# A change to a kernel

A Trainium2 kernel in Tile. Each change is traced through the code before it is run; then its result is given, and at the end why.

## The inputs

From the reference program:

~~~python
D_MODEL = 1024
BATCH = 1
SEQ = 2048
DEPTH = 1
HEAD_DIM = 64
A_HEADS = 6
A_WIDTH = A_HEADS * HEAD_DIM
GMLP_CHUNK = 128
POOL_WINDOWS = (2, 4, 8, 16)
B_GROUPS = len(POOL_WINDOWS)
B_GROUP_DIM = 64
B_WIDTH = B_GROUPS * B_GROUP_DIM
DILATED_CONFIGS = ((128, 1), (512, 4), (2048, 16))
C_HEADS_PER_GROUP = 2
C_GROUPS = len(DILATED_CONFIGS)
C_HEADS = C_GROUPS * C_HEADS_PER_GROUP
C_WIDTH = C_HEADS * HEAD_DIM
C_OUT_WIDTH = C_HEADS_PER_GROUP * HEAD_DIM
MIX_WIDTH = A_WIDTH + B_WIDTH + C_WIDTH
IN_WIDTH = 2 * A_WIDTH + B_WIDTH + 3 * C_WIDTH
OUT_WIDTH = A_WIDTH + B_WIDTH + C_OUT_WIDTH
N_BUCKETS = 32
MAX_DISTANCE = 1024
MEM_LEN = 256
X_HEADS = 4
X_HEAD_DIM = D_MODEL // X_HEADS
D_FF = 128 * ((8 * D_MODEL // 3 + 127) // 128)
CONV_WIDTH = 3
EPS = 1e-6
NEG_INF = -1e30
kernel_name = "hybrid_gmlp_pool_dilated_encoder"
~~~

The reference program's inputs, by name, type and shape:

~~~text
x: float32 [1, 2048, 1024]
mem: float32 [1, 256, 1024]
rel_table: float32 [32, 6]
mem_norm_g: float32 [1024]
norm_mix_g: float32 [1, 1024]
w_in: float32 [1, 1024, 2176]
b_in: float32 [1, 2176]
gmlp_v_g: float32 [1, 6, 64]
gmlp_w_s: float32 [1, 6, 128, 128]
gmlp_b_s: float32 [1, 6, 128]
pool_w: float32 [1, 4, 64, 64]
pool_b: float32 [1, 4, 64]
pool_scale: float32 [1, 256]
w_out: float32 [1, 768, 1024]
b_out: float32 [1, 1024]
norm_mem_g: float32 [1, 1024]
xattn_w_q: float32 [1, 1024, 1024]
xattn_w_kv: float32 [1, 1024, 2048]
xattn_w_o: float32 [1, 1024, 1024]
xattn_b_o: float32 [1, 1024]
norm_ffn_g: float32 [1, 1024]
ffn_w_up: float32 [1, 1024, 5632]
ffn_b_up: float32 [1, 5632]
ffn_conv_w: float32 [1, 3, 5632]
ffn_conv_b: float32 [1, 5632]
ffn_w_down: float32 [1, 2816, 1024]
ffn_b_down: float32 [1, 1024]
final_norm_g: float32 [1024]
~~~

## The kernel

This version passes the check below. Parts that the changes do not touch are left out, as marked.

~~~python
import math
from contextlib import ExitStack
import numpy as np
import concourse.bass as bass
import concourse.tile as tile
from concourse import mybir
from concourse.masks import make_identity
F32 = mybir.dt.float32
F32R = mybir.dt.float32r
I32 = mybir.dt.int32
AF = mybir.ActivationFunctionType
ALU = mybir.AluOpType
AX = mybir.AxisListType
PSUM = bass.MemoryType.PSUM
DRAM = bass.MemoryType.DRAM
P = 128
S = 2048
D = 1024
KD = D // P
NS = S // P
FF = 2816
NF = FF // P
EPS = 1e-6
WARM = 12
PT = ((2, 3, 4, 5, 6, 7), (0, 1, 2, 3, 4, 5, 6, 7), (1, 3, 5))
class Ctx:
    def __init__(self, tc, const):
        self.tc, self.nc = tc, tc.nc
        self.ident = const.tile([P, P], F32, name="ident")
        make_identity(self.nc, self.ident)
        self.ones = const.tile([P, P], F32, name="ones")
        self.nc.vector.memset(self.ones, 1.0)
        self.nc.scalar.activation(self.ones, self.ones, AF.Copy)
        with tc.tile_pool(name="warm", bufs=1, space=PSUM) as pw:
            pt = pw.tile([P, P], F32, name="pt")
            for _ in range(WARM):
                self.nc.tensor.matmul(pt, self.ones, self.ones, start=True, stop=True)
        self.r3 = const.tile([P, NS], F32, name="r3")
    def pools(self, es):
        def pool(name, bufs, **k):
            if k.get("space") != DRAM:
                k["reuse_waits"] = "tile"
            return es.enter_context(self.tc.tile_pool(name=name, bufs=bufs, **k))
        return pool
    def rsqrt(self, pool, ss, n, width, tag):
        nc = self.nc
        v = pool.tile([P, n], F32, name="rs_v", tag="rs_v" + tag)
        y = pool.tile([P, n], F32, name="rs_y", tag="rs_y" + tag)
        c = pool.tile([P, n], F32, name="rs_c", tag="rs_c" + tag)
# ... lines 50 to 52 left out
        for _ in range(3):
# ... lines 54 to 57 left out
    def rows_of(self, pool, psum, sq, n, out, scale):
        nc = self.nc
        pt = psum.tile([P, 2 * n], F32, name="pr", tag="pt")
        for j in range(n):
            nc.tensor.matmul(pt[:, 2 * j:2 * j + 2], sq[:, j * P:(j + 1) * P], self.ones[:, :2], start=True, stop=True)
        ss = pool.tile([P, n], F32, name="ssx", tag="ssx")
        nc.vector.tensor_copy(ss, pt.rearrange("p (n t) -> p n t", t=2)[:, :, 0])
        r = self.rsqrt(pool, ss, n, D, "x")
        nc.vector.tensor_scalar(out, r, scale, None, op0=ALU.mult)
    def spread(self, pool, pt, r):
        nc = self.nc
        for j in range(r.shape[1]):
            dg = pool.tile([P, P], F32, name="diag", tag="diag", bufs=2)
            nc.vector.tensor_scalar(dg, self.ident, r[:, j:j + 1], 1.0, op0=ALU.mult, op1=ALU.mult)
            nc.tensor.matmul(pt[:, j * P:(j + 1) * P], self.ones, dg, start=True, stop=True)
    def split_w(self, pool, src, hi_tag, name, n, hi_eng="pool", lo_eng="dve"):
        nc = self.nc
        hi = pool.tile([P, n], F32R, name=name + "h", tag=hi_tag + "h")
        lo = pool.tile([P, n], F32R, name=name + "l", tag=hi_tag + "l")
        if hi_eng == "pool":
            nc.gpsimd.tensor_scalar(hi, src, 1.0, 1.0, op0=ALU.mult, op1=ALU.mult)
        else:
            nc.scalar.activation(hi, src, AF.Copy)
        eng = nc.vector if lo_eng == "dve" else nc.gpsimd
        eng.tensor_tensor(lo, src, hi.bitcast(F32), op=ALU.subtract)
        return hi, lo
    def turn(self, out, src, rows=range(4)):
        pre = (slice(None),) * (len(src.shape) - 2)
        for a in rows:
            for b in range(4):
                ra, rb = slice(32 * a, 32 * a + 32), slice(32 * b, 32 * b + 32)
                self.nc.vector.transpose(out[(rb, *pre, ra)], src[(ra, *pre, rb)])
    def mm3(self, out, a, b, start, stop):
        mm = self.nc.tensor.matmul
        mm(out, a[0], b[0], start=start, stop=False)
        mm(out, a[0], b[1], start=False, stop=False)
        mm(out, a[1], b[0], start=False, stop=stop)
def ffn(cx, x2, w_up, b_up, conv, w_down, b_down, gn, g_fin, out):
    tc, nc = cx.tc, cx.nc
    H = S // 2
    with ExitStack() as es:
# ... lines 99 to 113 left out
        vec = cx.late.tile([P, 5, 2 * NF], F32, name="vec")
        nc.sync.dma_start(vec[:, 0:1], b_up)
        nc.sync.dma_start(vec[:, 1:5], conv)
        gk = cx.late.tile([P, 3, KD], F32, name="gk")
        for i, t in enumerate((gn, b_down, g_fin)):
            nc.sync.dma_start(gk[:, i], t)
        eps = one.tile([P, 1], F32, name="eps")
        nc.gpsimd.memset(eps, EPS)
        carry = one.tile([P, 2 * NF, 4], F32, name="carry")
        cols = {0: [(0, 342), (342, 342), (684, 342)], 1: [(1026, 342), (1368, 340), (1708, 340)]}
        last = [None]
        def load_w(pl, tag, src):
            st = stp.tile([P, D], F32, name="st", tag="st")
            last[0] = nc.sync.dma_start(st, src)
            return cx.split_w(pl, st, tag, tag, D)
        def prep_cols(ti, start, n):
            if start < H:
                rb = cx.rb[:, start:start + n]
            else:
                s0, s1 = start // P, (start + n + P - 1) // P
                rt = xq.tile([P, 342], F32, name="rt", tag="x", bufs=4)
                pt = pst.tile([P, 512], F32, name="pt", tag="pt")
# ... lines 136 to 138 left out
            hi = hp.tile([P, KD, 342], F32R, name="hth", tag=f"ht{ti}h")
            lo = hp.tile([P, KD, 342], F32R, name="htl", tag=f"ht{ti}l")
            for k in range(KD):
                pl, tag = (tp, "t") if start >= H and k % 2 else (xq, "x")
                xt = pl.tile([P, 342], F32, name="xt", tag=tag)
# ... lines 144 to 149 left out
        def up_tile(half, f, hts):
            wups.append(wups.pop(0))
            wh, wl = load_w(wups[-1], "wu", w_up[f])
            u = up.tile([P, H + 4], F32, name="u", tag="u")
# ... lines 154 to 159 left out
            for i, (c0, n) in enumerate(cols[half]):
# ... lines 161 to 163 left out
                pu = psu.tile([P, 512], F32, name="pu", tag="pu")
# ... lines 165 to 172 left out
            for i in range(2):
                b = i * 512
                t = tp.tile([P, 512], F32, name="t", tag="t")
# ... lines 176 to 181 left out
        def act_tile(half, f, hts, pl=actp, tag="a"):
# ... lines 183 to 186 left out
            ah = pl.tile([P, H], F32R, name="ah", tag=tag + "h")
            al = pl.tile([P, H], F32R, name="al", tag=tag + "l")
# ... lines 189 to 194 left out
        def down(acc, acts, wds, order):
            for d, c0, n in order:
                dl = slice(d * P, (d + 1) * P)
                sl = slice(c0, c0 + n)
                pd = psd.tile([P, 512], F32, name="pd", tag="pd")
                for j, (a, w) in enumerate(zip(acts, wds)):
                    cx.mm3(pd[:, :n], (w[0][:, dl], w[1][:, dl]), (a[0][:, sl], a[1][:, sl]), j == 0, j == len(acts) - 1)
                nc.vector.tensor_tensor(acc[:, d, sl], acc[:, d, sl], pd[:, :n], op=ALU.add)
        def load_acc(half):
            acc = accp.tile([P, KD, H], F32, name="acc", tag="acc")
            for d in range(KD):
                nc.sync.dma_start(acc[:, d], x2[d * P:(d + 1) * P, half * H:(half + 1) * H])
                nc.scalar.activation(acc[:, d], acc[:, d], AF.Identity, bias=gk[:, 1, d:d + 1])
            return acc
        def final(half, acc, c0, n, pool_tiles):
            cs = slice(c0, c0 + n)
            def work():
                if n <= 256:
                    return xq.tile([P, 256], F32, name="fw", tag="x")[:, :n]
                return tp.tile([P, 512], F32, name="fw", tag="t")[:, :n]
            apart = n <= 256
            sq = tp.tile([P, 512], F32, name="sq", tag="sq", bufs=1)[:, :n]
# ... lines 217 to 222 left out
            pr = pst.tile([P, 512], F32, name="pr", tag="pt")
# ... lines 224 to 229 left out
            r = sm.tile([P, m], F32, name="fr", tag="fr")
            v = sm.tile([P, m], F32, name="fv", tag="fv")
# ... lines 232 to 237 left out
            rb = (psu if half else pst).tile([P, 512], F32, name="rb", tag="pu" if half else "pt")[:, :n]
# ... lines 239 to 254 left out
        for half in range(2):
# ... lines 256 to 276 left out
            else:
                for t, (c0, n) in enumerate(((0, 512), (512, 256), (768, 256))):
                    down(acc, *pend, [(d, c0, n) for d in range(KD)])
                    final(half, acc, c0, n, PT[t])
DIL = (1, 4, 16)
WB = 384
SB = 2
ZB = 7
def mix_in(cx, x_t, gn, w_t, b_t, w_a, b_a, v_g, w_s, b_s, rel, onehot, mrow, tt, pw, pb, psc, edge, invw, zt, yt):
    tc, nc = cx.tc, cx.nc
    AH = 6
    AW = 384
    with ExitStack() as es:
# ... lines 290 to 295 left out
        wtp = pool("a_wt", 2)
        evp = pool("a_ev", 2)
        sm = pool("a_s", 2)
        pp = pool("a_pp", 1)
        stp = pool("a_st", 2)
        pst = pool("a_pst", 2, space=PSUM, side="right")
        ps = pool("a_ps", 5, space=PSUM)
        psp = pool("a_psp", 1, space=PSUM)
        dr = pool("a_dr", 1, space=DRAM)
        gk = one.tile([P, KD], F32, name="gk")
        nc.sync.dma_start(gk, gn)
        def load_w(pl, tag, src, n=D, **k):
            st = stp.tile([P, D], F32, name="st", tag="st")
            nc.sync.dma_start(st[:, :n], src)
            return cx.split_w(pl, st[:, :n], tag, tag, n, **k)
        def load_x(c):
            cs = slice(c * 512, (c + 1) * 512)
            xs = hp.tile([P, KD, 512], F32, name="xs", tag="hth") if c == 0 else None
            hi = hp.tile([P, KD, 512], F32R, name="hth", tag="hth")
            lo = hp.tile([P, KD, 512], F32R, name="htl", tag="htl")
            for k in range(KD):
                xt = xp.tile([P, 512], F32, name="xt", tag="xt") if c else xs[:, k]
                nc.sync.dma_start(xt, x_t[k * P:(k + 1) * P, cs])
                nc.scalar.activation(hi[:, k], xt, AF.Copy, scale=gk[:, k:k + 1])
                nc.vector.scalar_tensor_tensor(lo[:, k], xt, gk[:, k:k + 1], hi[:, k].bitcast(F32),
                                               op0=ALU.mult, op1=ALU.subtract)
                if c:
                    add_square(k, xt)
            return (hi, lo), xs
        sq = sqp.tile([P, 512], F32, name="sq")
        def add_square(k, xt):
            if k == 0:
                nc.scalar.activation(sq, xt, AF.Square)
            else:
                nc.scalar.activation(xt, xt, AF.Square)
                nc.gpsimd.tensor_tensor(sq, sq, xt, op=ALU.add)
        def stats():
            r = sm.tile([P, 4], F32, name="r4", tag="r4")
            cx.rows_of(sm, pst, sq, 4, r, 1.0)
            pt = pst.tile([P, 512], F32, name="pt", tag="pt")
            cx.spread(sm, pt, r)
            rb = hp.tile([P, 512], F32, name="rb", tag="rb")
            nc.scalar.activation(rb, pt, AF.Copy)
            return r, rb
        def t_block(b, ht, w=None):
            wh, wl = w or load_w(wtp, "wt", w_t[b])
            pz = ps.tile([P, 512], F32, name="pz", tag="pz")
            for k in range(KD):
                sl = slice(k * P, (k + 1) * P)
                cx.mm3(pz, (wh[:, sl], wl[:, sl]), (ht[0][:, k], ht[1][:, k]), k == 0, k == KD - 1)
            return pz
        def t_out(c, b, pz, rb):
            d = DIL[(b - 2) % 3] if b >= 2 else 1
            n = 512 // d
            zr = evp.tile([P, 512], F32, name="zr", tag="zr")
            nc.vector.tensor_tensor(zr, pz, rb, op=ALU.mult)
            z = evp.tile([P, d, n], F32, name="zt", tag="zt")
            nc.scalar.activation(z, zr.rearrange("p (l r) -> p r l", r=d), AF.Identity, bias=bt[:, b:b + 1])
            nc.scalar.dma_start(zt[b].rearrange("p (r l) -> p r l", r=d)[:, :, c * n:(c + 1) * n], z)
        def za(c, ht, r):
            u = vp.tile([P, 4, AH, 64], F32, name="u", tag="u")
            v = vp.tile([P, 4, AH, 64], F32, name="v", tag="v")
            for j in range(4):
                for i, t in ((1, v), (0, u)):
                    pz = ps.tile([P, 512], F32, name="pz", tag="pz")
                    for k in range(KD):
                        sl = slice(j * P, (j + 1) * P)
                        cx.mm3(pz[:, :AW], (ht[0][:, k, sl], ht[1][:, k, sl]),
                               tuple(w[:, k % 2, :] for w in wa[i][k // 2]), k == 0, k == KD - 1)
                    tj = t[:, j].rearrange("p h e -> p (h e)")
                    nc.vector.scalar_tensor_tensor(tj, pz[:, :AW], r[:, j:j + 1], ba[:, i * AW:(i + 1) * AW],
                                                   op0=ALU.mult, op1=ALU.add)
                    nc.scalar.activation(tj, tj, AF.Gelu_apprx_tanh)
            sq = vp.tile([P, 4, AH, 64], F32, name="vsq", tag="vl")
            nc.scalar.activation(sq, v, AF.Square)
            ss = sm.tile([P, 4, AH], F32, name="vss", tag="vss")
            nc.vector.tensor_reduce(ss, sq, axis=AX.X, op=ALU.add)
            r = cx.rsqrt(sm, ss.rearrange("p n h -> p (n h)"), 4 * AH, 64, "v")
            r4 = r.rearrange("p (n h) -> p n h", n=4)
            nc.vector.tensor_tensor(v, v, r4.unsqueeze(3).to_broadcast([P, 4, AH, 64]), op=ALU.mult)
            nc.vector.tensor_tensor(v, v, vg.rearrange("p (h e) -> p h e", h=AH).unsqueeze(1)
                                    .to_broadcast([P, 4, AH, 64]), op=ALU.mult)
            vh = vp.tile([P, 4, AH, 64], F32R, name="vh", tag="vh")
            vl = vp.tile([P, 4, AH, 64], F32R, name="vl", tag="vl")
            nc.scalar.activation(vh, v, AF.Copy)
            nc.vector.tensor_tensor(vl, v, vh.bitcast(F32), op=ALU.subtract)
            return u, vh, vl
        def gate(c, u, vh, vl):
            for h in range(AH):
                pg = pst.tile([P, 512], F32, name="pt", tag="pt")
                p4 = pg[:, :256].rearrange("p (n e) -> p n e", n=4)
                sl = slice(h * P, (h + 1) * P)
                cx.mm3(p4, (ws[0][:, sl], ws[1][:, sl]), (vh[:, :, h], vl[:, :, h]), True, True)
                nc.vector.scalar_tensor_tensor(u[:, :, h], p4, bs[:, h:h + 1], u[:, :, h], op0=ALU.add, op1=ALU.mult)
            y = vp.tile([P, 3, 512], F32, name="yt", tag="v")
            def turn(i):
                cx.turn(y.rearrange("p i (j s) -> p j i s", j=4),
                        u.rearrange("p j h e -> p j (h e)").rearrange("p j (i c) -> p j i c", i=3), (i,))
                if i == 3:
                    for i in range(3):
                        nc.scalar.dma_start(yt[i][:, c * 512:(c + 1) * 512], y[:, i])
            return turn
        def pool_params(i):
            bw = pp.tile([P, P], F32, name="bw", tag="bw")
            nc.gpsimd.memset(bw, 0.0)
            for a in range(2):
                nc.sync.dma_start(bw[a * 64:(a + 1) * 64, a * 64:(a + 1) * 64], pw[2 * i + a])
            w = cx.split_w(pp, bw, f"pw{i}", f"pw{i}", P)
            vec = pp.tile([P, 20], F32, name=f"pvec{i}")
            nc.sync.dma_start(vec[:, 0:1], pb[:, i:i + 1])
            nc.sync.dma_start(vec[:, 1:2], psc[:, i:i + 1])
            nc.sync.dma_start(vec[:, 2:3], invw[:, i:i + 1])
            nc.sync.dma_start(vec[:, 4:20], edge[:, i, :])
            return w, vec
        PN, M = 256, 8
        def pooling(i, c):
# ... lines 412 to 414 left out
            z = pp.tile([P, n], F32, name="z", tag="pz")
# ... lines 416 to 423 left out
            for step in range(2 + 2 * i):
# ... lines 425 to 427 left out
                dst = pp.tile([P, n], F32, name=f"s{step % 2}", tag=f"ps{step % 2}")
# ... lines 429 to 441 left out
        def pooled(c, parts):
            pt = psp.tile([P, 512], F32, name="pp", tag="pp")
            c0 = c * PN
            for i, hl in enumerate(parts):
                cx.mm3(pt[:, i * PN:(i + 1) * PN], pparams[i][0], hl, True, True)
            for i, hl in enumerate(parts):
                vec = pparams[i][1]
                yo = pp.tile([P, PN], F32, name="yo", tag=f"ps{i}")
                nc.vector.tensor_scalar(yo, pt[:, i * PN:(i + 1) * PN], vec[:, 0:1], vec[:, 1:2], op0=ALU.add, op1=ALU.mult)
                nc.scalar.dma_start(yt[3 + i][:, c0:c0 + PN], yo)
        wa = [[], []]
        def load_wa(i, q):
            wa[i].append(tuple(t.rearrange("p (k c) -> p k c", k=2)
                               for t in load_w(one, f"wa{i}{q}", w_a[i, :, q * 768:(q + 1) * 768], 768)))
        def bias_rows():
            rt = sm.tile([32, 6], F32, name="rt", bufs=1)
            nc.sync.dma_start(rt, rel)
            for g in range(3):
                oh = evp.tile([32, WB], F32, name="oh", tag="zt")
                nc.sync.dma_start(oh, onehot[g])
                pr = pst.tile([2, WB], F32, name="pr", tag="pt")
                nc.tensor.matmul(pr, rt[:, 2 * g:2 * g + 2], oh, start=True, stop=True)
                mr = evp.tile([2, WB], F32, name="mr", tag="zt")
                nc.sync.dma_start(mr, mrow.to_broadcast([2, WB]))
                nc.vector.tensor_tensor(mr, pr, mr, op=ALU.add)
                rd = dr.tile([2, WB], F32, name=f"rd{g}")
                nc.scalar.dma_start(rd, mr)
                for a in range(2):
                    nc.scalar.dma_start(tt[g, a, :P * WB].rearrange("(q w) -> q w", w=WB),
                                        rd[a:a + 1, :].to_broadcast([P, WB]))
        def load_gmlp():
            ba = one.tile([P, 2 * AW], F32, name="ba")
            nc.sync.dma_start(ba, b_a.to_broadcast([P, 2 * AW]))
            for i in (1, 0):
                for q in range(4):
                    load_wa(i, q)
            vg = one.tile([P, AW], F32, name="vg")
            nc.sync.dma_start(vg, v_g.to_broadcast([P, AW]))
            bs = one.tile([P, AH], F32, name="bs")
            nc.sync.dma_start(bs, b_s)
            return ba, vg, bs, load_w(one, "ws", w_s, AH * P)
        todo, ready, held, turns = [], [], [], []
        w0 = load_w(wtp, "wt", w_t[0])
        ht, xs = load_x(0)
        bt = pp.tile([P, 11], F32, name="bt")
        nc.sync.dma_start(bt, b_t)
        st = None
        for c in range(4):
            g = nxt = None
            for b, blk in enumerate((0, 1, 4, 7, 10, 3, 6, 9, 2, 5, 8)):
                if b == (ZB if c == 0 else 0):
                    if c == 0:
                        ba, vg, bs, ws = load_gmlp()
                    g = za(c, ht, st[0])
                pz = t_block(blk, ht, w0 if c == b == 0 else None)
                held.append((c, blk, pz))
                if c == 0 and b == SB:
                    for k in range(KD):
                        add_square(k, xs[:, k])
                    st = stats()
                if st:
                    for a in held:
                        t_out(*a, st[1])
                    held = []
                if b == 4 and c < 3:
                    nxt = load_x(c + 1)
                if b == (ZB + 2 if c == 0 else 2):
                    f = gate(c, *g)
                    turns = [(f, i) for i in range(4)]
                for _ in range(2 if c == 0 else 1):
                    if turns:
                        f, i = turns.pop(0)
                        f(i)
# ... lines 515 to 529 left out
            if nxt:
                ht, _ = nxt
                st = stats()
MJ = 1
UJ = (3, 3, 1)
KV_AT = (1, 1, 1, 1, 0, 1, 1, 1, 1, 0, 0, 0)
def mixer(cx, zt, yt, tt, mem, mem_t, gm, w_kv, w_qt, w_o, gx, a_d, vo_d, open_proj):
    tc, nc = cx.tc, cx.nc
    with ExitStack() as es:
        ek = ExitStack()
        pool = cx.pools(ek)
        st = pool("m_st", 3, side="right")
        kwp = pool("m_kw", 3, side="right")
        memp = pool("m_mem", 1, side="right")
# ... lines 544 to 546 left out
        stg = pool("m_stg", 1)
# ... lines 548 to 555 left out
        dr = pool("m_dr", 1, space=DRAM)
        psl = pool("m_psl", 2, space=PSUM)
        psp = pool("m_psp", 2, space=PSUM)
        pso = pool("m_pso", 2, space=PSUM)
        og = {g: dr.tile([S, 132], F32, name=f"og{g}") for g in (1, 2)}
        def mask_tiles(g):
            one_kt = DIL[g] == 16
            W, off = (P, 192) if one_kt else (2 * P, 128)
            mid = midp.tile([P, 2, 256], F32, name="mid", tag="mid")
# ... lines 565 to 570 left out
            if not one_kt:
                for i, sl in ((0, slice(0, 64)), (2, slice(192, 256))):
                    m = one.tile([P, 2, 256], F32, name="mk", tag=f"mk{i}")
# ... lines 574 to 577 left out
        def unit(g, u, masks):
            d = DIL[g]
            L = S // d
            pad = 0 if d == 16 else 64
            n = 512 + 2 * pad
            c0 = 512 * u
            z0 = pad if (g == 1 or u == 0) else 0
            z1 = n - pad if (g == 1 or u == 3) else n
            def stage(b, pd, dup, tag):
                w = 512 + 2 * pd
                y0, y1 = (z0, z1) if pd else (0, w)
                t = stg.tile([P, 2 if dup else 1, w], F32, name="stage", tag=tag)
                for lo, hi in ((0, y0), (y1, w)):
                    if lo < hi:
                        nc.vector.memset(t[:, :, lo:hi], 0.0)
                cs = slice(c0 - pd + y0, c0 - pd + y1)
                if dup:
                    for i in range(2):
                        nc.sync.dma_start(t[i * 64:(i + 1) * 64, :, y0:y1],
                                          zt[b, :, cs].rearrange("(a e) c -> e a c", a=2))
                else:
                    nc.sync.dma_start(t[:, 0, y0:y1], zt[b, :, cs])
                return t
            s = stage(5 + g, pad, True, "sk")
            kh = un[u % 2].tile([P, 2, n], F32R, name="kh", tag="kh")
            kl = un[u % 2].tile([P, 2, n], F32R, name="kl", tag="kl")
            nc.scalar.activation(kh, s, AF.Copy)
            nc.vector.tensor_tensor(kl, s, kh.bitcast(F32), op=ALU.subtract)
            s = stage(2 + g, 0, True, "sq")
            q = un[u % 2].tile([P, 2, 512], F32R, name="q", tag="q")
            nc.scalar.activation(q, s, AF.Copy, scale=0.125)
            nc.vector.scalar_tensor_tensor(q[64:P], s[64:P], 0.125, q[64:P].bitcast(F32),
                                           op0=ALU.mult, op1=ALU.subtract)
            s = stage(8 + g, pad, False, "sv")
            nt = n // P
            v = un[u % 2].tile([P, nt, 2, 2, 64], F32R, name="v", tag="v")
            for i0 in range(0, nt, 4):
                m = min(4, nt - i0)
                pt = psp.tile([P, 4, P], F32, name="pv", tag="pt")
                for i in range(m):
                    nc.tensor.transpose(pt[:, i], s[:, 0, (i0 + i) * P:(i0 + i + 1) * P], cx.ident)
                vh, vl = (v[:, i0:i0 + m, :, j] for j in range(2))
                p4 = pt[:, :m].rearrange("p t (a e) -> p t a e", a=2)
                nc.scalar.activation(vh, p4, AF.Copy)
                nc.vector.tensor_tensor(vl, p4, vh.bitcast(F32), op=ALU.subtract)
            def block(i, oe):
                pl = psl.tile([P, 2, 256], F32, name="pl", tag="pl")
                if g == 2:
                    parts = [(slice((2 * i + j) * P, (2 * i + j + 1) * P),) * 2 + (slice(j * P, (j + 1) * P), j)
                             for j in range(2)]
                    mk = masks[1]
                else:
                    parts = [(slice(i * P, (i + 1) * P), slice(i * P, (i + 2) * P), slice(0, 256), 0)]
                    first, last = (i == 0, i == 3) if g == 1 else (u == 0 and i == 0, u == 3 and i == 3)
                    mk = masks[0 if first else 2 if last else 1]
                for a in range(2):
                    for qs, ks, ws, _ in parts:
                        nc.tensor.matmul(pl[:, a, ws], q[:, a, qs], kh[:, a, ks], start=True, stop=False)
                        nc.tensor.matmul(pl[:, a, ws], q[:, a, qs], kl[:, a, ks], start=False, stop=True)
                lg = lgp.tile([P, 2, 256], F32, name="lg", tag="lg")
                for a in range(2):
                    for _, _, ws, j in parts:
                        nc.vector.tensor_tensor_reduce(out=lg[:, a, ws], in0=pl[:, a, ws], in1=mk[:, a, ws], scale=-1.0,
                                                       scalar=3e38, op0=ALU.add, op1=ALU.min,
                                                       accum_out=oe[:, j, 128 + a:129 + a])
                for a in range(2):
                    for _, _, ws, j in parts:
                        nc.scalar.activation(lg[:, a, ws], lg[:, a, ws], AF.Exp, scale=-1.0,
                                             bias=oe[:, j, 128 + a:129 + a], accum_out=oe[:, j, 130 + a:131 + a])
                pt = psp.tile([P, 4, P], F32, name="pt", tag="pt")
                for a in range(2):
                    for t in range(2):
                        nc.tensor.transpose(pt[:, 2 * a + t], lg[:, a, t * P:(t + 1) * P], cx.ident)
                ph = wk.tile([P, 4, P], F32R, name="ph", tag="ph")
                pl_ = wk.tile([P, 4, P], F32R, name="pl_", tag="pl_")
                nc.scalar.activation(ph, pt, AF.Copy)
                nc.vector.tensor_tensor(pl_, pt, ph.bitcast(F32), op=ALU.subtract)
                m = len(parts)
                po = pso.tile([P, 2, 2, 2, 64], F32, name="po", tag="po")
                for j in range(m):
                    for a in range(2):
                        ts = [j] if g == 2 else [0, 1]
                        for t in ts:
                            vi = 2 * i + t if g == 2 else i + t
                            for p in (ph, pl_):
                                nc.tensor.matmul(po[:, j, a].rearrange("p h e -> p (h e)"), p[:, 2 * a + t],
                                                 v[:, vi, a].rearrange("p h e -> p (h e)"),
                                                 start=t == ts[0] and p is ph, stop=t == ts[-1] and p is pl_)
                o4 = oe[:, :, 0:128].rearrange("p m (a e) -> p m a e", a=2)
                nc.scalar.activation(o4, po[:, :m, :, 0], AF.Copy)
                nc.vector.tensor_tensor(o4, o4, po[:, :m, :, 1], op=ALU.add)
            return block
        def merge(c, e):
            for g in (1, 2):
                nc.sync.dma_start(e[g], og[g][c * 512:(c + 1) * 512, :].rearrange("(n p) c -> p n c", p=P))
            mx = sm.tile([P, 4, 2], F32, name="mx", tag="mx")
            nc.vector.tensor_tensor(mx, e[0][:, :, 128:130], e[1][:, :, 128:130], op=ALU.min)
            nc.vector.tensor_tensor(mx, mx, e[2][:, :, 128:130], op=ALU.min)
            dm = sm.tile([P, 3, 4, 2], F32, name="dm", tag="dm")
# ... lines 677 to 679 left out
            wd = sm.tile([P, 3, 4, 2], F32, name="wd", tag="wd")
# ... lines 681 to 693 left out
            pt = psp.tile([P, 4, P], F32, name="pt", tag="pt")
            for j in range(4):
                nc.tensor.transpose(pt[:, j], e[0][:, j, :128], cx.ident)
            yo = wk.tile([P, 512], F32, name="yo", tag="ev", bufs=2)
            nc.scalar.activation(yo, pt.rearrange("p a e -> p (a e)"), AF.Copy)
            nc.scalar.dma_start(yt[5][c], yo)
        def to_dram(g, u, i, blk):
            m = 2 if g == 2 else 1
            oe = ox.tile([P, m, 132], F32, name="oe", tag="oe", bufs=6)
            blk(i, oe)
            ogv = og[g].rearrange("(l d) c -> d l c", d=DIL[g])
            if g == 2:
                for j in range(2):
                    nc.scalar.dma_start(ogv[4 * u + 2 * i + j], oe[:, j])
            else:
                nc.scalar.dma_start(ogv[u, i * P:(i + 1) * P, :], oe[:, 0])
        def attention():
# ... lines 711 to 714 left out
            for n, (g, u) in enumerate(units):
# ... lines 716 to 718 left out
                if g == 0:
# ... lines 720 to 722 left out
                    e = [ox.tile([P, 4, 132], F32, name=f"e{i}", tag=f"e{i}", bufs=1 if i else 3) for i in range(3)]
# ... lines 724 to 740 left out
        def load_w(src):
            t = st.tile([P, D], F32, name="st", tag="st")
            nc.sync.dma_start(t, src)
            kv_n[0] += 1
            hi, lo = "pool", "pool"
            return cx.split_w(kwp, t, "kw", "kw", D, hi_eng=hi, lo_eng=lo)
        gk = memp.tile([P, KD], F32, name="gk")
        nc.sync.dma_start(gk, gm)
        gq = memp.tile([P, KD], F32, name="gq")
        nc.sync.dma_start(gq, gx)
        ss = memp.tile([P, 2], F32, name="mss")
        for j in range(2):
            mt = st.tile([P, D], F32, name="st", tag="st")
            nc.sync.dma_start(mt, mem[j * P:(j + 1) * P])
            nc.scalar.activation(mt, mt, AF.Square, accum_out=ss[:, j:j + 1])
        rd = dr.tile([1, 256], F32, name="rd")
        nc.sync.dma_start(rd.rearrange("o (j p) -> p (o j)", p=P), cx.rsqrt(memp, ss, 2, D, "m"))
        rb = memp.tile([P, 256], F32, name="rb")
        nc.sync.dma_start(rb, rd.to_broadcast([P, 256]))
        mh = memp.tile([P, KD, 256], F32R, name="mh")
        ml = memp.tile([P, KD, 256], F32R, name="ml")
        for i in range(2):
            mt = st.tile([P, D], F32, name="st", tag="st")
# ... lines 764 to 772 left out
        def kv_step():
            kind, h = kv_todo.pop(0)
            kh = kvp.tile([P, 2, 256], F32R, name="kvh", tag="kvh")
            kl = kvp.tile([P, 2, 256], F32R, name="kvl", tag="kvl")
            for e in range(2):
                wh, wl = load_w(w_kv[kind * 8 + 2 * h + e])
                pt = psk.tile([P, 512], F32, name="pt", tag="pk")
# ... lines 780 to 785 left out
            if kind == 0:
                for dp in range(4):
                    pt = psk.tile([P, 512], F32, name="pt", tag="pk")
# ... lines 789 to 793 left out
                    ev = wk.tile([P, 2, 256], F32, name="ev", tag="ev", bufs=2)
# ... lines 795 to 799 left out
            else:
                for mb in range(2):
                    for hf in range(2):
                        pt = psk.tile([P, 512], F32, name="pt", tag="pk")
# ... lines 804 to 808 left out
                        ev = wk.tile([P, 2, 256], F32, name="ev", tag="ev", bufs=2)
# ... lines 810 to 814 left out
def shape_constants():
    dl = np.arange(WB) - 192
    onehot = np.zeros((3, 32, WB), np.float32)
    for g, d in enumerate(DIL):
        rel = dl * d
        ret = (rel > 0).astype(np.int32) * 16
        n = np.abs(rel)
        large = 8 + (np.log(np.maximum(n, 1) / 8) / math.log(1024 / 8) * 8).astype(np.int32)
        b = ret + np.where(n < 8, n, np.minimum(large, 15))
        onehot[g, b, np.arange(WB)] = (np.abs(dl) <= 64)
    mrow = np.where(np.abs(dl) <= 64, 0.0, -1e30).astype(np.float32)[None]
    edge = np.ones((P, 2, 16), np.float32)
    invw = np.ones((P, 2), np.float32)
    for gi, w in enumerate((2, 4, 8, 16)):
        pos = np.arange(S)
        cnt = np.clip(pos + w // 2, 0, S) - np.clip(pos - w // 2, 0, S)
        rows = slice((gi % 2) * 64, (gi % 2) * 64 + 64)
        edge[rows, gi // 2, :8] = (w / cnt[:8]).astype(np.float32)
        edge[rows, gi // 2, 8:] = (w / cnt[-8:]).astype(np.float32)
        invw[rows, gi // 2] = 1.0 / w
    return onehot, mrow, edge, invw
class OutProj:
    def __init__(self, cx, late, es, eo, x_t, yt, w_out, b_out, x1_d):
        self.cx, self.x_t, self.yt, self.x1_d = cx, x_t, yt, x1_d
        pool = cx.pools(es)
        self.st = pool("c_st", 2, side="right")
# ... lines 841 to 846 left out
        self.ps = [pool("o_ps", 2, space=PSUM, side="right")]
        self.bo = late.tile([P, KD], F32, name="bo")
        cx.nc.sync.dma_start(self.bo, b_out)
        self.w = [self.load_w(wps[i], "wo", w_out[i * P:(i + 1) * P, :], sw) for i in range(6)]
    def load_w(self, pl, tag, src, st=None):
        t = (st or self.st).tile([P, D], F32, name="st", tag="st")
        self.cx.nc.sync.dma_start(t, src)
        return self.cx.split_w(pl, t, tag, tag, D)
    def chunk(self, c, each=None):
        nc = self.cx.nc
        cs = slice(c * 512, (c + 1) * 512)
        y = []
        for i in range(6):
            t = self.op.tile([P, 512], F32, name="y", tag="y", bufs=3)
            nc.sync.dma_start(t, self.yt[5][c] if i == 5 else self.yt[i][:, cs])
            yh = self.yp.tile([P, 512], F32R, name="yh", tag="yh")
            yl = self.yp.tile([P, 512], F32R, name="yl", tag="yl")
# ... lines 864 to 866 left out
        for d in range(KD):
            ds = slice(d * P, (d + 1) * P)
            xt = self.op.tile([P, 512], F32, name="xt", tag="xt")
            nc.sync.dma_start(xt, self.x_t[ds, cs])
            pt = self.ps[d % len(self.ps)].tile([P, 512], F32, name="pt", tag="pt")
# ... lines 872 to 877 left out
def xattn(cx, proj, es, eo, a_d, vo_d, b_o, x1_d, x2_d):
    tc, nc = cx.tc, cx.nc
    N2 = 256
    with es:
# ... lines 882 to 887 left out
        sm, load_w = proj.sm, proj.load_w
        bo2 = cx.late.tile([P, KD], F32, name="bo2")
        nc.sync.dma_start(bo2, b_o)
        am = []
        def load_am(d):
            if d % 2:
                k = len(am)
                am.append(load_w(res, f"am{k}", a_d[k * P:(k + 1) * P, :]))
# ... lines 896 to 901 left out
        pw = pool("c_p", 1, side="right")
        vm = [load_w(rv, f"vm{k}", vo_d[k * P:(k + 1) * P, :]) for k in range(8)]
        ps = pool("c_ps", 2, space=PSUM)
        def load_x(s):
            xt = xp.tile([P, KD, P], F32, name="x1", tag="x1")
            nc.sync.dma_start(xt, x1_d[:, s * P:(s + 1) * P].rearrange("(k p) s -> p k s", p=P))
            hh = hp.tile([P, KD, P], F32R, name="hh", tag="hh")
            hl = hp.tile([P, KD, P], F32R, name="hl", tag="hl")
            nc.scalar.activation(hh, xt, AF.Copy)
            nc.gpsimd.tensor_tensor(hl, xt, hh.bitcast(F32), op=ALU.subtract)
            sq = xp.tile([P, KD, P], F32, name="sx", tag="sx", bufs=1)
            ssq = xp.tile([P, P], F32, name="ssq", tag="ssq")
            nc.scalar.activation(sq, xt, AF.Square)
            nc.vector.tensor_reduce(ssq, sq.rearrange("p k s -> p s k"), axis=AX.X, op=ALU.add)
            return hh, hl, ssq
        def logits(s):
# ... lines 918 to 921 left out
            if s + 1 < NS:
                xs.append(load_x(s + 1))
                rs.append(sm.tile([P, 1], F32, name="r", tag="r"))
            pl = ps.tile([P, 4, 256], F32, name="pl", tag="pl")
# ... lines 926 to 932 left out
            p = pw.tile([P, 4, 256], F32, name="p", tag="p")
            mx = sm.tile([P, 4], F32, name="mx", tag="mx")
            nm = sm.tile([P, 4], F32, name="nm", tag="nm")
            dn = sm.tile([P, 4], F32, name="dn", tag="dn")
            rd = sm.tile([P, 4], F32, name="rd", tag="rd")
# ... lines 938 to 948 left out
        def turn(p):
            pt = pw.tile([P, KD, P], F32, name="pt", tag="pt", bufs=2)
            cx.turn(pt, p.rearrange("p (k m) -> p k m", k=KD))
            return pt
        def parts(pts):
            ph = wk.tile([P, KD, N2], F32R, name="ph", tag="ph", bufs=1)
            pl = wk.tile([P, KD, N2], F32R, name="pl_", tag="pl_", bufs=1)
            for k in range(0, KD, 4):
                for j, pt in enumerate(pts):
                    js = slice(j * P, (j + 1) * P)
                    nc.scalar.activation(ph[:, k:k + 4, js], pt[:, k:k + 4], AF.Copy)
                    nc.vector.tensor_tensor(pl[:, k:k + 4, js], pt[:, k:k + 4], ph[:, k:k + 4, js].bitcast(F32),
                                            op=ALU.subtract)
            return ph, pl
        def pv(q, pt):
            cs = slice(q * N2, (q + 1) * N2)
            sq = wk.tile([P, N2], F32, name="sq", tag="sq", bufs=2)
            for d in range(KD):
                ds = slice(d * P, (d + 1) * P)
                xt = wk.tile([P, N2], F32, name="xr", tag="xr", bufs=4)
                nc.sync.dma_start(xt, x1_d[ds, cs])
                po = psv.tile([P, N2], F32, name="po", tag="po")
                for k in range(KD):
                    cx.mm3(po, (vm[k][0][:, ds], vm[k][1][:, ds]), (pt[0][:, k], pt[1][:, k]), k == 0, k == KD - 1)
                nc.vector.scalar_tensor_tensor(xt, po, bo2[:, d:d + 1], xt, op0=ALU.add, op1=ALU.add)
                nc.scalar.dma_start(x2_d[ds, cs], xt)
                if d == 0:
                    nc.scalar.activation(sq, xt, AF.Square)
                else:
                    s1 = wk.tile([P, N2], F32, name="s1", tag="s1", bufs=1)
                    nc.scalar.activation(s1, xt, AF.Square)
                    nc.gpsimd.tensor_tensor(sq, sq, s1, op=ALU.add)
            return sq
        def stats(q, sq):
            cx.rows_of(sm, pst, sq, 2, cx.r3[:, 2 * q:2 * q + 2], 1.0)
            n = min(S // 2 + 2 - q * N2, N2)
            if n > 0:
                pt = pst.tile([P, N2], F32, name="pt", tag="pt")
                cx.spread(sm, pt, cx.r3[:, 2 * q:2 * q + 2])
                nc.scalar.activation(cx.rb[:, q * N2:q * N2 + n], pt[:, :n], AF.Copy)
        xs, rs = [load_x(0)], [sm.tile([P, 1], F32, name="r", tag="r")]
        nxt = [turn(logits(0)), turn(logits(1))]
        sq = None
        for q in range(NS // 2):
            pp, nxt = nxt, []
            more = q + 1 < NS // 2
            if more:
                p = logits(2 * q + 2)
            pt = parts(pp)
            if more:
                nxt = [turn(p), turn(logits(2 * q + 3))]
            if sq is not None:
                stats(q - 1, sq)
            sq = pv(q, pt)
        stats(q, sq)
def body(tc, x_t, gmix, w_t, b_t, w_a, b_a, v_g, w_s, b_s, rel, oh, mrow, pw, pb, psc, edge, invw, mem, mem_t, gm, w_kv, w_qt,
         w_o, gmem, w_out, b_out, b_o, w_up, b_up, conv, w_down, b_down, gffn, gfin, out):
    with tc.tile_pool(name="const", bufs=1) as const, tc.tile_pool(name="scratch", bufs=1, space=DRAM) as dr:
        cx = Ctx(tc, const)
        tt = dr.tile([3, 2, P * WB + P], F32, name="tt")
        zt = dr.tile([11, P, S], F32, name="zt")
        yt = [dr.tile([P, S], F32, name=f"yt{i}") for i in range(5)]
        yt.append([dr.tile([P, 512], F32, name=f"yt5{c}") for c in range(4)])
        a_d = dr.tile([D, D], F32, name="a_d")
        vo_d = dr.tile([D, D], F32, name="vo_d")
        x1_d = dr.tile([D, S], F32, name="x1_d")
        x2_d = dr.tile([D, S], F32, name="x2_d")
        mix_in(cx, x_t, gmix, w_t, b_t, w_a, b_a, v_g, w_s, b_s, rel, oh, mrow, tt, pw, pb, psc, edge, invw, zt, yt)
        late, es, eo = ExitStack(), ExitStack(), ExitStack()
        proj = []
        def open_proj():
            cx.late = late.enter_context(tc.tile_pool(name="late", bufs=1, side="right", reuse_waits="tile"))
            cx.rb = cx.late.tile([P, S // 2 + 2], F32, name="rb")
            proj.append(OutProj(cx, cx.late, es, eo, x_t, yt, w_out, b_out, x1_d))
            return proj[0].chunk
        mixer(cx, zt, yt, tt, mem, mem_t, gm, w_kv, w_qt, w_o, gmem, a_d, vo_d, open_proj)
        with late:
            xattn(cx, proj[0], es, eo, a_d, vo_d, b_o, x1_d, x2_d)
            ffn(cx, x2_d, w_up, b_up, conv, w_down, b_down, gffn, gfin, out)
def _layout(i):
    col = lambda v: v.reshape(-1, P).T
    blk = lambda w: w.reshape(KD, P, -1, P).transpose(2, 1, 0, 3).reshape(-1, P, D)
    w_in, b_in = i["w_in"][0], i["b_in"][0]
    onehot, mrow, edge, invw = shape_constants()
    f = dict(
        x_t=i["x"][0].T, gmix=col(i["norm_mix_g"][0]),
        w_t=blk(w_in[:, 768:]), b_t=col(b_in[768:]),
        w_a=w_in[:, :768].reshape(KD, P, 2, 384).transpose(2, 1, 0, 3).reshape(2, P, KD * 384), b_a=b_in[None, :768],
        v_g=i["gmlp_v_g"].reshape(1, 384), w_s=i["gmlp_w_s"][0].transpose(2, 0, 1).reshape(P, 768),
        b_s=i["gmlp_b_s"][0].T,
        rel=i["rel_table"], oh=onehot, mrow=mrow,
        pw=i["pool_w"][0], pb=i["pool_b"].reshape(2, P).T, psc=i["pool_scale"].reshape(2, P).T,
        edge=edge, invw=invw,
        mem=i["mem"][0], mem_t=i["mem"][0].T, gm=col(i["mem_norm_g"]), w_kv=blk(i["xattn_w_kv"][0]), w_qt=i["xattn_w_q"][0].T,
        w_o=i["xattn_w_o"][0], gmem=col(i["norm_mem_g"][0]),
        w_out=i["w_out"][0], b_out=col(i["b_out"][0]), b_o=col(i["xattn_b_o"][0]),
        w_up=blk(i["ffn_w_up"][0]), b_up=i["ffn_b_up"][0].reshape(1, 2 * NF, P).transpose(2, 0, 1),
# ... lines 1046 to 1050 left out
def kernel(**inputs):
# ... lines 1052 to 1055 left out
    for name, a in _layout({k: np.asarray(v) for k, v in inputs.items()}).items():
        a = np.ascontiguousarray(a)
        arrays[f"in_{name}_dram"] = a
        args.append(nc.dram_tensor(f"in_{name}_dram", a.shape, mybir.dt.from_np(a.dtype), kind="ExternalInput").ap())
    args.append(nc.dram_tensor("out_0_dram", (1, D, S), F32, kind="ExternalOutput").ap()[0])
# ... lines 1061 to 1065 left out
~~~

## The check

Each version is built for the chip and then run in the instruction-level simulator with its race detector on. The run must end, and the outputs must be finite and agree with the reference within bounds. A version can fail by a data race, a semaphore race, a deadlock, NaN or inf, wrong values, a read of memory that it has not written, or a refusal by the build. The simulator fills memory that was never written with NaN and refuses most reads of bytes that still belong to an earlier tile. Tile gives a tile its slot at its first write; tiles of one tag take their slots in the order in which the code first writes them, while other ready work may be reordered; a deadlock over slots is found when the kernel is built. The race detector takes semaphore waits and drains, with what follows from them, as order. Queue order serves between TensorE's matmuls and transposes, except in the row-tile case below; on another engine it does not order a compute instruction's write after an earlier compute instruction's read, whatever the distance. It also counts as data races, when nothing orders them, two engines on one PSUM bank and 32-partition quadrant, reads included; two matmuls from different row tiles of one tiling mode into one bank and quadrant; and two Pool instructions in which different Q7 cores both read or both write the same 16 partitions, the cores being counted from each operand's start partition. A wait on an engine's compute instruction covers its earlier compute instructions. Most reads of SBUF or PSUM bytes last written under another tensor's name are refused, padding included.

## Change 1, to the kernel above

~~~diff
--- before.py
+++ after.py
@@ -79,7 +79,7 @@
         else:
             nc.scalar.activation(hi, src, AF.Copy)
         eng = nc.vector if lo_eng == "dve" else nc.gpsimd
-        eng.tensor_tensor(lo, src, hi.bitcast(F32), op=ALU.subtract)
+        self.split = eng.tensor_tensor(lo, src, hi.bitcast(F32), op=ALU.subtract)
         return hi, lo
     def turn(self, out, src, rows=range(4)):
         pre = (slice(None),) * (len(src.shape) - 2)
@@ -281,8 +281,9 @@
 DIL = (1, 4, 16)
 WB = 384
 SB = 2
-ZB = 7
-def mix_in(cx, x_t, gn, w_t, b_t, w_a, b_a, v_g, w_s, b_s, rel, onehot, mrow, tt, pw, pb, psc, edge, invw, zt, yt):
+ZB = 6
+TB = 5
+def mix_in(cx, x_t, gn, w_t, b_t, w_v, b_v, w_a, b_a, v_g, w_s, b_s, rel, onehot, mrow, tt, pw, pb, psc, edge, invw, zt, vt, yt):
     tc, nc = cx.tc, cx.nc
     AH = 6
     AW = 384
@@ -352,6 +353,21 @@
             z = evp.tile([P, d, n], F32, name="zt", tag="zt")
             nc.scalar.activation(z, zr.rearrange("p (l r) -> p r l", r=d), AF.Identity, bias=bt[:, b:b + 1])
             nc.scalar.dma_start(zt[b].rearrange("p (r l) -> p r l", r=d)[:, :, c * n:(c + 1) * n], z)
+        def v_rows(c, ht, r):
+            bv = evp.tile([P, 512], F32, name="bv", tag="zt")
+            nc.sync.dma_start(bv[:, :AW], b_v.to_broadcast([P, AW]))
+            pz = [ps.tile([P, 512], F32, name="pz", tag="pz") for _ in range(4)]
+            for q in range(4):
+                w = [t.rearrange("p (k c) -> p k c", k=2) for t in load_w(wtp, "wt", w_v[:, q * 768:(q + 1) * 768], 768)]
+                for j in range(4):
+                    sl = slice(j * P, (j + 1) * P)
+                    for k in (2 * q, 2 * q + 1):
+                        cx.mm3(pz[j][:, :AW], (ht[0][:, k, sl], ht[1][:, k, sl]), tuple(t[:, k % 2] for t in w),
+                               k == 0, k == KD - 1)
+            for j in range(4):
+                z = evp.tile([P, 512], F32, name="zv", tag="zr")
+                nc.vector.scalar_tensor_tensor(z[:, :AW], pz[j][:, :AW], r[:, j:j + 1], bv[:, :AW], op0=ALU.mult, op1=ALU.add)
+                nc.scalar.dma_start(vt[c * 512 + j * P:c * 512 + (j + 1) * P, :], z[:, :AW])
         def za(c, ht, r):
             u = vp.tile([P, 4, AH, 64], F32, name="u", tag="u")
             v = vp.tile([P, 4, AH, 64], F32, name="v", tag="v")
@@ -483,18 +499,20 @@
         todo, ready, held, turns = [], [], [], []
         w0 = load_w(wtp, "wt", w_t[0])
         ht, xs = load_x(0)
-        bt = pp.tile([P, 11], F32, name="bt")
+        bt = pp.tile([P, 8], F32, name="bt")
         nc.sync.dma_start(bt, b_t)
         st = None
         for c in range(4):
             g = nxt = None
-            for b, blk in enumerate((0, 1, 4, 7, 10, 3, 6, 9, 2, 5, 8)):
+            for b, blk in enumerate((0, 1, 4, 7, None, 3, 6, 2, 5)):
                 if b == (ZB if c == 0 else 0):
                     if c == 0:
                         ba, vg, bs, ws = load_gmlp()
                     g = za(c, ht, st[0])
-                pz = t_block(blk, ht, w0 if c == b == 0 else None)
-                held.append((c, blk, pz))
+                if blk is None:
+                    v_rows(c, ht, st[0])
+                else:
+                    held.append((c, blk, t_block(blk, ht, w0 if c == b == 0 else None)))
                 if c == 0 and b == SB:
                     for k in range(KD):
                         add_square(k, xs[:, k])
@@ -508,10 +526,11 @@
                 if b == (ZB + 2 if c == 0 else 2):
                     f = gate(c, *g)
                     turns = [(f, i) for i in range(4)]
-                for _ in range(2 if c == 0 else 1):
+                for _ in range(2 if c == 0 else b >= TB):
                     if turns:
                         f, i = turns.pop(0)
-                        f(i)
+                        with tc.issue_after(cx.split.ins):
+                            f(i)
                 if b == 6 and c == 1:
                     bias_rows()
                 if c == 0 and b == 6:
@@ -533,7 +552,7 @@
 MJ = 1
 UJ = (3, 3, 1)
 KV_AT = (1, 1, 1, 1, 0, 1, 1, 1, 1, 0, 0, 0)
-def mixer(cx, zt, yt, tt, mem, mem_t, gm, w_kv, w_qt, w_o, gx, a_d, vo_d, open_proj):
+def mixer(cx, zt, vt, yt, tt, mem, mem_t, gm, w_kv, w_qt, w_o, gx, a_d, vo_d, open_proj):
     tc, nc = cx.tc, cx.nc
     with ExitStack() as es:
         ek = ExitStack()
@@ -583,43 +602,46 @@
             c0 = 512 * u
             z0 = pad if (g == 1 or u == 0) else 0
             z1 = n - pad if (g == 1 or u == 3) else n
-            def stage(b, pd, dup, tag):
+            def stage(b, pd, tag):
                 w = 512 + 2 * pd
                 y0, y1 = (z0, z1) if pd else (0, w)
-                t = stg.tile([P, 2 if dup else 1, w], F32, name="stage", tag=tag)
+                t = stg.tile([P, 2, w], F32, name="stage", tag=tag)
                 for lo, hi in ((0, y0), (y1, w)):
                     if lo < hi:
                         nc.vector.memset(t[:, :, lo:hi], 0.0)
-                cs = slice(c0 - pd + y0, c0 - pd + y1)
-                if dup:
-                    for i in range(2):
-                        nc.sync.dma_start(t[i * 64:(i + 1) * 64, :, y0:y1],
-                                          zt[b, :, cs].rearrange("(a e) c -> e a c", a=2))
-                else:
-                    nc.sync.dma_start(t[:, 0, y0:y1], zt[b, :, cs])
+                for i in range(2):
+                    nc.sync.dma_start(t[i * 64:(i + 1) * 64, :, y0:y1],
+                                      zt[b, :, c0 - pd + y0:c0 - pd + y1].rearrange("(a e) c -> e a c", a=2))
                 return t
-            s = stage(5 + g, pad, True, "sk")
+            s = stage(5 + g, pad, "sk")
             kh = un[u % 2].tile([P, 2, n], F32R, name="kh", tag="kh")
             kl = un[u % 2].tile([P, 2, n], F32R, name="kl", tag="kl")
             nc.scalar.activation(kh, s, AF.Copy)
             nc.vector.tensor_tensor(kl, s, kh.bitcast(F32), op=ALU.subtract)
-            s = stage(2 + g, 0, True, "sq")
+            s = stage(2 + g, 0, "sq")
             q = un[u % 2].tile([P, 2, 512], F32R, name="q", tag="q")
             nc.scalar.activation(q, s, AF.Copy, scale=0.125)
             nc.vector.scalar_tensor_tensor(q[64:P], s[64:P], 0.125, q[64:P].bitcast(F32),
                                            op0=ALU.mult, op1=ALU.subtract)
-            s = stage(8 + g, pad, False, "sv")
             nt = n // P
+            s = stg.tile([P, nt, P], F32, name="stage", tag="sv")
+            rows = vt[:, g * P:(g + 1) * P].rearrange("(l r) c -> r l c", r=d)
+            if g == 2:
+                nc.sync.dma_start(s, rows[4 * u:4 * u + 4].rearrange("r l c -> l r c"))
+            else:
+                rows, k0 = rows[u if g == 1 else 0], (0 if g == 1 else c0) - pad
+                t0, t1 = int(z0 > 0), nt - (z1 < n)
+                if t0:
+                    nc.vector.memset(s[:64, 0], 0.0)
+                    nc.sync.dma_start(s[64:, 0], rows[:64])
+                if t1 < nt:
+                    nc.vector.memset(s[64:, t1], 0.0)
+                    nc.sync.dma_start(s[:64, t1], rows[L - 64:])
+                nc.sync.dma_start(s[:, t0:t1], rows[k0 + t0 * P:k0 + t1 * P].rearrange("(t p) c -> p t c", p=P))
             v = un[u % 2].tile([P, nt, 2, 2, 64], F32R, name="v", tag="v")
-            for i0 in range(0, nt, 4):
-                m = min(4, nt - i0)
-                pt = psp.tile([P, 4, P], F32, name="pv", tag="pt")
-                for i in range(m):
-                    nc.tensor.transpose(pt[:, i], s[:, 0, (i0 + i) * P:(i0 + i + 1) * P], cx.ident)
-                vh, vl = (v[:, i0:i0 + m, :, j] for j in range(2))
-                p4 = pt[:, :m].rearrange("p t (a e) -> p t a e", a=2)
-                nc.scalar.activation(vh, p4, AF.Copy)
-                nc.vector.tensor_tensor(vl, p4, vh.bitcast(F32), op=ALU.subtract)
+            s4 = s.rearrange("p t (a e) -> p t a e", a=2)
+            nc.scalar.activation(v[:, :, :, 0], s4, AF.Copy)
+            nc.vector.tensor_tensor(v[:, :, :, 1], s4, v[:, :, :, 0].bitcast(F32), op=ALU.subtract)
             def block(i, oe):
                 pl = psl.tile([P, 2, 256], F32, name="pl", tag="pl")
                 if g == 2:
@@ -1001,19 +1023,20 @@
                 stats(q - 1, sq)
             sq = pv(q, pt)
         stats(q, sq)
-def body(tc, x_t, gmix, w_t, b_t, w_a, b_a, v_g, w_s, b_s, rel, oh, mrow, pw, pb, psc, edge, invw, mem, mem_t, gm, w_kv, w_qt,
+def body(tc, x_t, gmix, w_t, b_t, w_v, b_v, w_a, b_a, v_g, w_s, b_s, rel, oh, mrow, pw, pb, psc, edge, invw, mem, mem_t, gm, w_kv, w_qt,
          w_o, gmem, w_out, b_out, b_o, w_up, b_up, conv, w_down, b_down, gffn, gfin, out):
     with tc.tile_pool(name="const", bufs=1) as const, tc.tile_pool(name="scratch", bufs=1, space=DRAM) as dr:
         cx = Ctx(tc, const)
         tt = dr.tile([3, 2, P * WB + P], F32, name="tt")
-        zt = dr.tile([11, P, S], F32, name="zt")
+        zt = dr.tile([8, P, S], F32, name="zt")
+        vt = dr.tile([S, 384], F32, name="vt")
         yt = [dr.tile([P, S], F32, name=f"yt{i}") for i in range(5)]
         yt.append([dr.tile([P, 512], F32, name=f"yt5{c}") for c in range(4)])
         a_d = dr.tile([D, D], F32, name="a_d")
         vo_d = dr.tile([D, D], F32, name="vo_d")
         x1_d = dr.tile([D, S], F32, name="x1_d")
         x2_d = dr.tile([D, S], F32, name="x2_d")
-        mix_in(cx, x_t, gmix, w_t, b_t, w_a, b_a, v_g, w_s, b_s, rel, oh, mrow, tt, pw, pb, psc, edge, invw, zt, yt)
+        mix_in(cx, x_t, gmix, w_t, b_t, w_v, b_v, w_a, b_a, v_g, w_s, b_s, rel, oh, mrow, tt, pw, pb, psc, edge, invw, zt, vt, yt)
         late, es, eo = ExitStack(), ExitStack(), ExitStack()
         proj = []
         def open_proj():
@@ -1021,7 +1044,7 @@
             cx.rb = cx.late.tile([P, S // 2 + 2], F32, name="rb")
             proj.append(OutProj(cx, cx.late, es, eo, x_t, yt, w_out, b_out, x1_d))
             return proj[0].chunk
-        mixer(cx, zt, yt, tt, mem, mem_t, gm, w_kv, w_qt, w_o, gmem, a_d, vo_d, open_proj)
+        mixer(cx, zt, vt, yt, tt, mem, mem_t, gm, w_kv, w_qt, w_o, gmem, a_d, vo_d, open_proj)
         with late:
             xattn(cx, proj[0], es, eo, a_d, vo_d, b_o, x1_d, x2_d)
             ffn(cx, x2_d, w_up, b_up, conv, w_down, b_down, gffn, gfin, out)
@@ -1032,7 +1055,8 @@
     onehot, mrow, edge, invw = shape_constants()
     f = dict(
         x_t=i["x"][0].T, gmix=col(i["norm_mix_g"][0]),
-        w_t=blk(w_in[:, 768:]), b_t=col(b_in[768:]),
+        w_t=blk(w_in[:, 768:1792]), b_t=col(b_in[768:1792]),
+        w_v=w_in[:, 1792:].reshape(KD, P, 384).transpose(1, 0, 2).reshape(P, KD * 384), b_v=b_in[None, 1792:],
         w_a=w_in[:, :768].reshape(KD, P, 2, 384).transpose(2, 1, 0, 3).reshape(2, P, KD * 384), b_a=b_in[None, :768],
         v_g=i["gmlp_v_g"].reshape(1, 384), w_s=i["gmlp_w_s"][0].transpose(2, 0, 1).reshape(P, 768),
         b_s=i["gmlp_b_s"][0].T,
~~~

### Trace

1. The hunks in order.
- `split_w` stores its `lo` instruction as `self.split`.
- `ZB` goes from 7 to 6, `TB = 5` is new, and `mix_in` gains `w_v, b_v, vt`.
- New `v_rows`: `bv` (tag "zt") and `z` (tag "zr") in `evp`, four "pz" tiles in `ps`, weights under tag "wt", stores to `vt`.
- `bt` shrinks to [P, 8]. The block list has 9 entries, with `None` at b=4.
- Turns are paced by `b >= TB` and placed under `issue_after`.
- `mixer` gains `vt`. `stage` always duplicates. The "sv" stage loads token rows from `vt`, and the PE transposes into `psp` "pt" are removed.
- `body`: `zt` is [8, P, S] and `vt` is [S, 384].
- `_layout` splits `w_in` at column 1792.

2. Do the columns split correctly? IN_WIDTH = 768 + 256 + 1152 = 2176. Columns 768:1792 are 1024 wide, or 8 blocks: pool 0-1, q 2-4, k 5-7. The list holds 0,1,4,7,3,6,2,5, which is all eight, and `bt[:, b:b + 1]` reaches at most index 7. The old blocks 8-10 are columns 1792:2176, 384 wide, and group g sits at `g * P`. `w_v` is laid out [p, k*384 + c], so slice q holds k = 2q and 2q+1, matching `t[:, k % 2]`.

3. Is `st` set before `v_rows`? For c=0, `stats()` runs at b=SB=2 and `v_rows` at b=4. For c≥1, `st = stats()` closes the previous chunk. The output is [token, column] with `ht[.][:, k, sl]` stationary. `r[:, j:j + 1]` is the per-token factor for tokens j*128 to j*128+127, as `rows_of` builds it. The operands are one PSUM input, one SBUF input and an SBUF pointer scalar, all starting at partition 0, on VectorE.

4. PSUM slots and written-bits. `ps` has 5 slots. At c=0, b=0..2 hold three "pz" tiles, flushed at b=2, and b=3 is flushed at once. The four new tiles need the earlier ones to be read by `t_out`, which needs only `rb` and the "zr" and "zt" slots. Each `pz[j]` is a [P, 512] fp32 tile, one whole bank. `start` comes only at k=0 (q=0) and `stop` at k=7 (q=3). The four groups interleave, and the Trainium skill, page "PSUM — Partial Sum Buffer", states that a first matmul clears bits only in its own bank. No group therefore wipes another. Only `[:, :AW]` is written and read.

5. Can "zt", "zr" or "wt" close a cycle? `bv` holds one of the two "zt" slots from its DMA until the j=3 read. The four `zv` tiles use "zr", and each waits only on the store two tiles back. No "zt" tile is written between `bv` and its last read, because `held` is empty at b=4. The next `t_out` (b=5) takes the other slot. The "wt" tiles for q=2 wait for the q=0 matmuls, which need only `pz[0..3]` and `ht`. The `bv` DMA on the sync queue waits for the store of the b=2 `z`, which does not depend on it. The chain has no loop. The new tiles ([P, 512] under 2 KiB tags, 768 columns under 1024-column tags) enlarge no tag.

6. Do all turns run? For c=0, `za` is at b=6 and `gate` at b=8, where two turns run (i=0,1). The rest depend on lines 515 to 529, which are mostly left out. The old code agrees with this count: gate at b=9, two turns each at b=9 and b=10. If nothing drains them, turns 2 and 3 stay in `turns` into c=1. There `range(b >= TB)` is empty at b=0 and b=1, and at b=2 `turns = [(f, i) ...]` overwrites the list. The store of `yt[0..2]` for chunk 0 lives in `if i == 3`, so it would never be traced. Also, `za(1, ...)` at b=0 allocates tag "v" while `y` of chunk 0 is half written.

7. That count rests on the visible lines only. Whether the tail of the chunk loop drains `turns` lies in the left-out lines 515 to 529. For c≥1 the turns run at b=5,6,7,8, exactly four, so those chunks need no drain. The old schedule needed none either: four turns at b=9,10 for c=0, and b=2..5 for the rest. Nothing printed drains the list, and the passing code had no use for a drain. On the printed lines, chunk 0 emits only turns 0 and 1.

8. What follows from the two lost turns? `turn(0)` and `turn(1)` write `y[32b.., j, i, 0:32]` and `[32:64]`. Nothing reads `y`, so it is released after those writes, and the "v" slot passes on without deadlock. `yt[0..2][:, 0:512]` is never written. `OutProj.chunk(0)` executes `nc.sync.dma_start(t, ... self.yt[i][:, cs])` with cs = 0:512 for i=0,1,2. That reads DRAM scratch that no instruction wrote, while columns 512 onward are written by chunks 1-3. The unwritten bytes reach `yh`, `yl` and `x1_d`, and then the first 512 output tokens.

9. `issue_after(cx.split.ins)`. At b≥5 the last `split_w` is from `load_w` in `t_block`, with `lo_eng="dve"`, so the edge orders VectorE transposes behind an earlier-traced VectorE instruction. That split waits on its "wt" slot, freed by matmuls two blocks back, which need nothing from the turns. The edge points backward in trace order and adds no cycle.

10. The new "sv" loads.
- g=2: d=16, L=128, nt=4. `rows[4u:4u+4]` as l, r, c fills s [128, 4, 128], and tile index 2i+t matches residue `4 * u + 2 * i + j`.
- g=1: n=640, nt=5, t0=1, t1=4, k0=-64. The main load covers rows 64:448, tile 0 gets rows 0:64 in its upper half, and tile 4 gets rows 448:512 in its lower half.
- g=0, u=0: t0=1, t1=5, rows 64:576. u=1: rows 448:1088. u=3: k0=1472, t1=4, rows 1472:1984, then 1984:2048.
Every partition of every tile is written by a memset or a DMA on disjoint halves, and all indices stay inside `vt`. All 16 row blocks of `vt` are stored by `v_rows` (c=0..3, j=0..3).

11. The split into `v`. ScalarE writes `v[:, :, :, 0]` as F32R, and VectorE subtracts with two SBUF inputs that both start at partition 0. The removed block takes its "pt" uses with it, and "sv" remains nt*128 = n columns wide.

12. Weighing. The new matmul path, slots and loads all close. The fault is the turn schedule: with gate at the last index b=8 of a 9-entry loop, chunk 0 loses turns 2 and 3 and its `yt` store, on every schedule, unless an unseen line drains the list. The first symptom is the load of never-written `yt[0][:, 0:512]` in `chunk(0)`. A refusal of that read is expected to come first, and NaN in the outputs is the next most likely form.

Verdict before the run: it reads memory that it has not written, or goes out of bounds (chance of passing: 22 in 100).

### Result

The version produced NaN or inf.

~~~text
NonfiniteError: yt0_89 has 65536 nan elements, 100%
~~~

## Trying a fix

Steps 6 and 8 found this. The 65536 NaN elements are 128 rows by 512 columns, the chunk 0 part of `yt0`; 100% means that none was written. Chunk 0 needs all four turns at b=8, where its gate runs, because no later b remains.

~~~diff
--- before.py
+++ after.py
@@ -527,5 +527,5 @@
                     f = gate(c, *g)
                     turns = [(f, i) for i in range(4)]
-                for _ in range(2 if c == 0 else b >= TB):
+                for _ in range(4 if c == 0 else b >= TB):
                     if turns:
                         f, i = turns.pop(0)
~~~

In chunk 0 the list is filled only at b=8, so `range(4 ...)` now pops turns 0 to 3 there, and turn 3 traces the three `yt` stores. Chunks 1 to 3 keep their four turns at b=5 to 8. No tile is added, and the edge still points back to the split of the last `t_block`. The main risk is a second fault in lines 515 to 529, such as work placed at b=9 or b=10, or in the new value path. Chance of passing: 80 in 100.

The patched version passed the check.

The run confirms that the two missing turns and their store were the fault, and that no second fault stopped the check; the patched version was not run on a chip. The patch cures it and keeps the change. It gives up pacing in chunk 0: four turns now stand together at b=8, where the passing kernel traced two at each of two blocks. A loop after the block loop, still inside the chunk loop, that pops what is left in `turns` should also do (not run).

## Why change 1 failed

The rule that decides the case comes from the code: the store into `yt[i]` stands under `if i == 3`, so it is traced only if the fourth turn is popped before the list is replaced. The passing kernel had 11 entries and `ZB = 7`, so its gate came at b=9, and two turns ran at each of b=9 and b=10. A chip would be harmed too: the code never writes these bytes, so the projection of the first 512 tokens would use stale DRAM (not run).

The trace in hindsight. Steps 6 to 8 found the cause. Step 12 misjudged the form of the report: "A refusal of that read is expected to come first". The run stopped on NaN elements of `yt0`. That ranking was a guess. Step 7 rested on left-out lines, and the result settles that they do not drain `turns` for chunk 0. Step 6's doubt about tag "v" with `y` half written also closes, since the build found no deadlock. Step 5 is wrong in a detail: only the last two `zv` tiles wait on the store two tiles back. The first two take slots of earlier `zr` tiles, whose last use is the ScalarE activation in `t_out`. In step 9, the split at b=5 waits on the q=2 matmuls of `v_rows`, one block back and not two. Neither detail makes a cycle. The patched version keeps `v_rows` and the "sv" loads unchanged, which agrees in the simulator with steps 2 to 4 and 10, and with step 5's finding that the chain has no loop.

To carry over. When a loop is shortened or a trigger index such as `ZB + 2` moves, count how many items of a deferred list are popped before the loop ends or the list is reassigned, especially where the last item holds the store. A never-written part of a DRAM scratch tile was reported here as NaN.
